# A change to a kernel

A Trainium2 kernel in raw Bass. Each change is traced through the code before it is run; then its result is given, and at the end why.

## The inputs

From the reference program:

~~~python
D_MODEL = 2048
BATCH = 1
SEQ = 256
DEPTH = 1
MIX_WIDTH = D_MODEL
DIFF_WIDTH = MIX_WIDTH // 2
MLA_WIDTH = MIX_WIDTH - DIFF_WIDTH
DH_DIFF = 64
DV_DIFF = 2 * DH_DIFF
H_DIFF = DIFF_WIDTH // DV_DIFF
QK_NOPE = 128
QK_ROPE = 64
QK_HEAD = QK_NOPE + QK_ROPE
V_MLA = 128
H_MLA = MLA_WIDTH // V_MLA
Q_LORA = 512
KV_LORA = 256
ROPE_THETA = 10000.0
D_FF = ((8 * D_MODEL + 3 * 256 - 1) // (3 * 256)) * 256
REL_BUCKETS = 32
REL_MAX_DIST = 128
Q_BLOCK = 128
EPS = 1e-6
Q_DIFF_COLS = H_DIFF * 2 * DH_DIFF
K_DIFF_COLS = H_DIFF * 2 * DH_DIFF
V_DIFF_COLS = H_DIFF * DV_DIFF
IN_COLS = Q_DIFF_COLS + K_DIFF_COLS + V_DIFF_COLS + Q_LORA + KV_LORA + QK_ROPE
CONV_WIDTH = D_MODEL // 2
CONV_K = 3
HEAD_DIM = 128
ATTN_WIDTH = D_MODEL // 2
N_HEADS = ATTN_WIDTH // HEAD_DIM
D_FF_2 = 4 * D_MODEL
BLOCK_Q = 128
SPLIT_SIZES = (CONV_WIDTH, CONV_WIDTH, CONV_WIDTH,
               ATTN_WIDTH, ATTN_WIDTH, ATTN_WIDTH,
               N_HEADS, D_MODEL, D_MODEL)
def setup_inputs(seed=0):
    out = dict(first_inputs(seed))
    for name, value in second_inputs(seed + 1).items():
        if name != "x":
            out[name + "_2"] = value
    return out
def setup_inputs(seed=0):
    import zlib
    import numpy as np
    out = dict(_drawn_inputs(seed))
    spreads = {}
    factors = {'g_norm1': 8.0,
     'g_q_diff': 8.0,
     'g_k_diff': 8.0,
     'lambda_vecs': 8.0,
     'g_subln': 8.0,
     'g_q_a': 8.0,
     'g_kv_a': 8.0,
     'g_q_mla': 8.0,
     'g_k_mla': 8.0,
     'g_norm2': 6.931,
     'g_mix_2': 3.077,
     'b_gate_2': 8.0,
     'g_mlp_2': 15.387,
     'g_final_2': 7.314,
     'b_f_2': 4.275}
    for name, (base, spread) in spreads.items():
        noise = np.random.default_rng([zlib.crc32(name.encode()), seed]).standard_normal(out[name].shape)
        drawn = base * np.exp(spread * noise) if base else spread * noise
        out[name] = __import__('jax').numpy.asarray(drawn.astype(out[name].dtype))
    for name, factor in factors.items():
        out[name] = (out[name] * factor).astype(out[name].dtype)
    return out
~~~

## The kernel

This version passes the check below. Parts that the changes do not touch are left out, as marked.

~~~python
import concourse.bass as bass
from concourse import mybir
from contextlib import ExitStack, contextmanager
import math
import numpy as np
F32 = mybir.dt.float32
F32R = mybir.dt.float32r
ACT = mybir.ActivationFunctionType
ALU = mybir.AluOpType
AX = mybir.AxisListType
P = 128
S = 256
TT = S // P
D = 2048
DC = D // P
NW = 512
UC = 2
DU = 2
# ... lines 19 to 46 left out
NROW1 = sum(k for _, k in ROWS1.values())
NROW2 = sum(k for _, k in ROWS2.values())
# ... lines 49 to 52 left out
NPRO = 32
PRO_RING = 4
GAPS = [0] * 12 + [2 * ((i + 1) * 24 // 39 - i * 24 // 39) for i in range(38)] + [0] * 3 + [2]
LAST_OUT = 2 * len(GAPS) - 1
ORDER = "".join("w" + "a" * g for g in GAPS)
assert len(GAPS) == 54 and sum(GAPS) == 80 - NPRO
# ... lines 59 to 67 left out
WIDE = len(LOAD_OF)
GT2 = PARTS.index("gt2")
assert WIDE == 80 and sum(n for _, _, n in PROLOGUE) == NPRO
S_TURNS = 5
S_STEPS = 4
# ... lines 73 to 95 stand in the diff
    if a < WIDE:
        return [LOAD_OF[a][0]] if last_of_group(a) else []
    return [len(GROUPS) + (a - WIDE) // 4] if a % 4 == 3 else []
def sums_by(a):
    if a < NPRO:
# ... lines 101 to 119 left out
def modulation(u):
    def products(v):
        after = [0, 1] if v == 0 else [v // DU + 1]
        if v == LAST_OUT:
            after = [len(GAPS) - 1]
        elif v % DU or after == [len(GAPS) - 1]:
            after = []
        return [NPRO + LOADS_A.index(k) for j in after if v >= 0 and j < len(LOADS_W) - 1
# ... lines 128 to 133 stand in the diff
    events += [("columns", n) for a in early(u - 1) for n in completed(a)]
    return events + [("part", a) for a in early(u) + products(u)]
def takes_bank(what, n_):
    return what != "part" or (NPRO <= n_ < WIDE and n_ % 2 == 0) or (LEAD <= n_ < NPRO and LOAD_OF[n_][1] == 0)
def banks_of(u):
    return sum(2 if what == "row" else 1 for what, n_ in modulation(u) if takes_bank(what, n_))
def pieces_of(n_):
    kind, k0, n = GROUPS[n_]
    return list(range(k0 // UC, (k0 + n) // UC)) if kind == 1 else []
# ... lines 143 to 145 left out
class Ledger:
# ... lines 147 to 150 left out
    def next(self, kind):
        self.n[kind] = self.n.get(kind, 0) + 1
        return self.value(kind, self.n[kind])
    def value(self, kind, n, times=1):
        if self.i is None or not self.per.get(kind, 0):
            return n
        return n + self.i * (times * self.per[kind])
    def landed(self, ld):
        return self.value("load", 16 * (ld // RAW + 1), 16 // RAW)
    @contextmanager
    def turns(self, i, count, per):
        before = dict(self.n)
        self.i, self.per = i, {"load": per.get("split", 0) // DU, **per}
# ... lines 164 to 169 left out
def build(nc, A, out, scr_bias, scr_x):
    ctx = ExitStack()
    with ctx:
        def sb(name, shape, dt=F32, c=ctx):
            return c.enter_context(nc.sbuf_tensor(name, shape, dt))
        def sem(name):
            return ctx.enter_context(nc.semaphore(name))
        sb("to_line", [P, 96])
        raw = sb("raw", [P, RAW, DU * UC * NW])
        w_hi = sb("w_hi", [P, SPL, UC * NW], F32R)
        w_lo = sb("w_lo", [P, SPL, UC * NW], F32R)
        with ExitStack() as c1:
            xT = sb("xT", [P, DC, S], F32, c1)
            early_mix = sb("early_mix", [P, 2, DU * UC * NW], F32, c1)
        mixT_hi = sb("mixT_hi", [P, DC, S], F32R)
        mixT_lo = sb("mixT_lo", [P, DC, S], F32R)
        with ExitStack() as c1:
            actT_hi = sb("actT_hi", [P, DC, S], F32R, c1)
            actT_lo = sb("actT_lo", [P, DC, S], F32R, c1)
# ... lines 189 to 194 left out
        sb("stretch", [P, 2 * DC * S])
# ... lines 196 to 199 left out
        wide = sb("wide", [P, TT, D])
        work = sb("work", [P, 2, TT * NW])
        stg, sq = work[:, 0, :], work[:, 1, :]
# ... lines 203 to 265 left out
        def mixes1(half_, m, n=1):
# ... lines 267 to 269 left out
        acc = [ctx.enter_context(nc.psum_tensor(f"acc{i}", [P, TT, NW], F32)) for i in range(3)]
        bank = [ctx.enter_context(nc.psum_tensor(f"bank{i}", [P, NW], F32)) for i in range(2)]
# ... lines 272 to 278 left out
        unit_used = sem("unit_used")
# ... lines 280 to 284 left out
        bank_hi = sem("bank_hi")
        tmp_ready = sem("tmp_ready")
        tmp_used = sem("tmp_used")
        stg_ready = sem("stg_ready")
# ... lines 289 to 301 left out
        dch = sem("dch")
# ... lines 303 to 351 left out
        y_ready = sem("y_ready")
        y_scaled = sem("y_scaled")
        y_out = sem("y_out")
        mixed_ready = sem("mixed_ready")
        sums_ready = sem("sums_ready")
# ... lines 357 to 362 stand in the diff
                    -1: [("qkN", 2), ("v", 4)], 0: [("qkT", 2)], 7: [("qk", 1)], 9: [("qkN", 1)], 11: [("qkT", 1)],
                    15: [("qk", 3)], 17: [("qkN", 3)], 19: [("qkT", 3)], 23: [("v", 5)]}.get(v, [])
            w = v - 24
            if w == 7:
                todo.append(("lat0",))
# ... lines 368 to 396 left out
        UNITS = len(SLOTS)
# ... lines 398 to 400 left out
        def _(pe):
            L = Ledger()
            def wait_bank():
# ... lines 404 to 406 left out
                if before:
                    pe.wait_ge(bank_free[b], before if L.i is None else before + L.i * (L.per["bank"] // 2))
# ... lines 409 to 411 left out
            def unit(p, act, k0, first, last, width=NW, todo=()):
                u = L.n.get("unit", 0)
                if first:
# ... lines 415 to 419 left out
                for c in range(UC):
                    for t in range(TT):
                        for s, (x, w) in enumerate(((0, w_hi), (0, w_lo), (1, w_hi))):
                            last_mm = pe.matmul(acc[p][:, t, 0:width], act[x][:, k0 + c, t * P:(t + 1) * P],
                                                w[:, u % SPL, c * NW:c * NW + width],
                                                start=first and c == 0 and s == 0,
                                                stop=last and c == UC - 1 and s == 2)
                last_mm.then_inc(unit_used, 1)
                run(todo)
                modulate()
            opened = [0, 0]
            def part_sums(a):
# ... lines 432 to 442 left out
                begins, ends = (r == 0, r == n_ - 1) if a < NPRO else (a % 2 == 0, a % 2 == 1)
# ... lines 444 to 456 left out
            def part_columns(n_):
                wide_ = n_ < len(GROUPS) and GROUPS[n_][2] == 8
                pe.wait_ge(part_ready, L.value("groups", sums_of(n_), 4))
                b, _ = wait_bank()
# ... lines 461 to 468 left out
            def part_row(n_):
                pe.wait_ge(part_ready, L.value("groups", sums_of(n_), 4))
                for j in range(2):
                    b, _ = wait_bank()
# ... lines 473 to 483 left out
            def modulate():
                for what, n_ in modulation(L.n["unit"] - 1):
                    if what != "part" or n_ < WIDE:
                        {"part": part_sums, "columns": part_columns, "row": part_row}[what](n_)
            ACTT, MIXT = (actT_hi, actT_lo), (mixT_hi, mixT_lo)
# ... lines 489 to 494 left out
            def normT(first=0, last=DC):
                if first == 0:
                    pe.wait_ge(diag_ready, L.next("diag"))
                for k in range(first, last, 2):
                    b, _ = wait_bank()
# ... lines 500 to 505 left out
            def group(p, act, chunks, k0=0, width=NW, at=None, ready=None):
                for j in range(chunks // UC):
                    if ready:
                        ready(j)
                    unit(p, act, k0 + UC * j, j == 0, j == chunks // UC - 1, width)
                    if at and j in at:
                        at[j]()
# ... lines 513 to 516 left out
            def loop(count, per, body):
                with pe.Fori(0, count) as i:
                    with L.turns(i, count, per):
                        body(i)
# ... lines 521 to 524 left out
            def cols_of(a, n):
                pe.wait_ge((rows_in, rows2_in)[a], 16 * (len(ROWS1), len(ROWS2))[a])
                b, _ = wait_bank()
# ... lines 528 to 530 left out
            b, _ = wait_bank()
# ... lines 532 to 534 left out
            def gain_columns():
                pe.wait_ge(gain_in, 16 * 4)
                b, _ = wait_bank()
                pe.matmul(bank[b][:, 0:NW], ones[0:1, :], gains_row[:, 0:NW], start=True, stop=True) \
                    .then_inc(bank_full[b], 1)
            def mirror_chunk(n_):
                pe.wait_ge(bias_in, 16)
                b, _ = wait_bank()
# ... lines 543 to 554 left out
            def qkT(g):
                pe.wait_ge(stg_ready, L.next("stg"))
                for t in range(TT):
                    fills["qk", g, t] = turn(lambda j: stg[:, t * NW + j * P:t * NW + (j + 1) * P], 4)
            def latT(nch):
                pe.wait_ge(stg_ready, L.next("stg"))
# ... lines 561 to 563 left out
            def qkvT(kind, g):
                pe.wait_ge(stg_ready, L.next("stg"))
# ... lines 566 to 640 left out
            for w in range(24, 28):
# ... lines 642 to 650 left out
                for c in range(2):
# ... lines 652 to 656 left out
                    if p == 1:
                        ins.then_inc(unit_used, 1)
# ... lines 659 to 661 left out
                modulate()
            def outputs_taken(h):
                for j in range(UC):
                    taken(fills["out", h + j])
            for u in range(16):
                if u < 4:
                    outputs_taken(UC * u)
                unit((u // 4) % 2, MIXT, UC * (u % 4), u % 4 == 0, u % 4 == 3, todo=window(52 + u) + heads_at(u))
            for g in range(3):
                at = {j: lambda j=j: run(heads_at(16 + j)) for j in range(3)} if g == 0 else None
                group(g % 2, MIXT, 8, k0=8, at=at, ready=(lambda j: outputs_taken(H + UC * j)) if g == 0 else None)
            def group_by_halves(p, act, k0, n):
# ... lines 674 to 676 left out
                for t in range(TT):
                    for j in range(n):
                        if t == 0:
                            pe.wait_ge(lo_ready, L.next("unit"))
                        for c in range(UC):
                            for s, (x, w) in enumerate(((0, w_hi), (0, w_lo), (1, w_hi))):
                                ins = pe.matmul(acc[p][:, t, :], act[x][:, k0 + UC * j + c, t * P:(t + 1) * P],
                                                w[:, (u0 + j) % SPL, c * NW:(c + 1) * NW],
                                                start=j == 0 and c == 0 and s == 0,
                                                stop=j == n - 1 and c == UC - 1 and s == 2)
                        if t == 1:
                            ins.then_inc(unit_used, 1)
# ... lines 689 to 691 left out
            modulate()
# ... lines 693 to 696 left out
            def turn_stage(i=None):
                for k in range(0, 4, 2):
                    turn(lambda j: stg[:, (j % 2) * NW + (k + j // 2) * P:(j % 2) * NW + (k + j // 2 + 1) * P], 4)
            def down(extra, at=None, k0=0, accs=(0, 1)):
                for g in range(4):
                    if g == 0 and extra:
                        extra()
                    group(accs[g % 2], MIXT, 4, k0=k0, at=at(g) if at else None)
            def acc_taken(p):
                m = L.n[("acc", p)]
                L.next(("acc", p))
                pe.wait_ge(acc_free[p], L.value(("acc", p), m))
            def product(dst, x, u, c, first, last):
                for s, (k, w) in enumerate(((0, w_hi), (0, w_lo), (1, w_hi))):
                    ins = pe.matmul(dst, x[k], w[:, u % SPL, c * NW:(c + 1) * NW], start=first and s == 0,
                                    stop=last and s == 2)
                return ins
            def next_slot():
# ... lines 715 to 743 stand in the diff
                    for s, (k, w) in enumerate(((0, w_hi), (0, w_lo), (1, w_hi))):
# ... lines 745 to 758 stand in the diff
                    turn(lambda j: x_res[:, j % 2, (k + j // 2) * P:(k + j // 2 + 1) * P], 4)
            def split_taken():
                n0 = L.n["bank"] - 2
                def f():
                    for n_ in (n0, n0 + 1):
                        m = n_ // 2 + 1
                        pe.wait_ge(bank_free[n_ % 2], m if L.i is None else m + L.i * (L.per["bank"] // 2))
                return f
            group(0, ACTT, DC, at={j: lambda j=j: normT(2 * j + 4, 2 * j + 6) for j in range(6)}, ready=ready)
# ... lines 768 to 789 stand in the diff
            group(0, ACTT, DC)
            group(1, ACTT, DC)
            def last_hidden():
                pe.wait_ge(stg_ready, L.next("stg"))
                turn_stage()
            down(taken_, at=lambda g: {1: last_hidden} if g == 1 else None)
            down(split_taken(), at=lambda g: {1: lambda: x_group(4 + g)} if g else None, k0=4)
            L.n["act"] = F1 // NW
            ready = normed_ready()
            def halfT(k, what):
                src = (sq, stg)[what]
                if k == 0:
                    if what == 0:
                        pe.wait_ge(stg_ready, L.next("stg"))
# ... lines 804 to 807 left out
            for g in range(6):
# ... lines 809 to 817 left out
                group(g % 2, ACTT, DC, at=at, ready=ready if g == 0 else None)
# ... lines 819 to 822 left out
            def forget():
                pe.wait_ge(f_split, 1)
                lgt_wait()
                for k in range(DC):
                    pe.matmul(acc[2][0:2 * H, 0, 0:S], f_both[:, k, :], actT_hi[:, k, :], start=k == 0, stop=False)
                    ins = pe.matmul(acc[2][0:H, 0, 0:S], f_both[:, k, 0:H], actT_lo[:, k, :], start=False,
                                    stop=k == DC - 1)
# ... lines 830 to 850 left out
            for g in range(6):
# ... lines 852 to 854 left out
                group(g % 2, ACTT, DC, at=at)
# ... lines 856 to 920 left out
            pe.wait_ge(mixed_ready, 2 * S_STEPS)
# ... lines 922 to 936 left out
        def _(sp):
            n = [0]
            def load(view, i=None, per=0, width=NW, kind="w"):
# ... lines 940 to 944 left out
                if before:
# ... lines 946 to 949 left out
                    if before[-1] == "w":
                        sem_, m = lo_ready, SPLIT_BY[count - 1]
# ... lines 952 to 957 left out
                    sp.wait_ge(sem_, m if i is None or not step else i * step + m)
# ... lines 959 to 969 left out
            def columns_of(a):
                kind, k0, n_ = GROUPS[LOAD_OF[a][0]]
                r, col, high = LOAD_OF[a][1], kind * D + k0 * P, DC // n_ * P
# ... lines 973 to 987 left out
            def ada(i=None, per=0):
                a = NPRO + LOADS_A.index(n[0])
                if a < WIDE:
                    view, width = columns_of(a)
                    load(view, i, per, width=width, kind="a")
                    return
                r, col = a % 4 * 4 * P, GT2 * D + (a - WIDE) // 4 * NW
                load(A["w_ada"][r:r + 4 * P, bass.ds(col if i is None else i * NW + col, NW)]
                     .rearrange("(k p) n -> p k n", p=P), i, per, kind="a")
            def group(w, row, rows_, col, width=NW, i=None, per=0):
                for r in range(row, row + rows_, 4 * P):
                    load(w[r:r + 4 * P, bass.ds(col, width)].rearrange("(k p) n -> p k n", p=P), i, per, width)
            def loop(count, per, body):
                start = n[0]
                with sp.Fori(0, count) as i:
                    body(i)
                assert n[0] - start == per and per % RAW == 0
                n[0] += (count - 1) * per
            def pairs(w, row, rows_):
                per = rows_ // (4 * P) * 2
                def body(i):
                    for g in range(2):
                        group(w, row, rows_, i * (2 * NW) + g * NW, i=i, per=per)
                loop(D // (2 * NW), per, body)
# ... lines 1012 to 1015 left out
            for _ in range(LEAD):
                early_ada()
            for k0, n_ in SEGMENTS:
                for g in (0, 2, 4):
                    group(A["w_in"], k0 * P, n_ * P, g * NW)
            for g in (1, 3, 5):
                group(A["w_in"], 0, D, g * NW)
            group(A["w_in"], 0, D, LAT)
            group(A["w_in"], 0, D, LAT + NW, width=KV_LORA + ROPE)
            for g in range(4):
                group(A["w_q_b"], 0, Q_LORA, g * 2 * QKH, width=2 * QKH)
            for g in range(2):
                load(A["w_kv_b"][:, g * 2 * NW:(g + 1) * 2 * NW].rearrange("(k p) n -> p k n", p=P), width=2 * NW)
            for row in (0, D // 2):
                for g in range(4):
                    group(A["w_out"], row, D // 2, g * NW)
            def gate_up(col, i=None, per=0):
                group(A["w_gate"], 0, D, col, i=i, per=per)
                group(A["w_up"], 0, D, col, i=i, per=per)
            def down(w, row, i=None, per=0):
# ... lines 1036 to 1048 stand in the diff
                down(A["w_down"], (block_ - 1) * NW)
            gate_up(F1 - NW)
            for block_ in (2, 1):
                down(A["w_down"], F1 - block_ * NW)
            for col in conv_cols:
                group(A["w_in_2"], 0, D, col)
            loop(6, 4, lambda i: group(A["w_in_2"], 0, D, i * NW + 3072, i=i, per=4))
            pairs(A["w_conv_out_2"], 0, D // 2)
            pairs(A["w_attn_out_2"], 0, D // 2)
            def gates(i):
                for g in range(2):
                    if i is None:
# ... lines 1061 to 1066 left out
                    group(A["w_in_2"], 0, D, gcol, i=i, per=8)
            sp.wait_ge(attw_ready, 3 * H)
            gates(None)
            loop(3, 8, gates)
            loop(4, 4, lambda i: group(A["w_mix_out_2"], 0, D, i * NW, i=i, per=4))
            group(A["w_ff1_2"], 0, D, 0)
            def down_of(blocks):
                for g in range(4):
                    for block_ in blocks:
                        load(A["w_ff2_2"][block_ * NW:(block_ + 1) * NW, g * NW:(g + 1) * NW]
                             .rearrange("(k p) n -> p k n", p=P))
            for q in range(F2_PAIRS):
                for r in range(0, D, 4 * P):
                    for block_ in (2 * q + 1, 2 * q + 2):
                        load(A["w_ff1_2"][r:r + 4 * P, block_ * NW:(block_ + 1) * NW]
                             .rearrange("(k p) n -> p k n", p=P))
                down_of((2 * q - 1, 2 * q) if q else (0,))
            group(A["w_ff1_2"], 0, D, F2 - NW)
# ... lines 1085 to 1094 left out
        def _(act):
            L = Ledger()
            def link(ins):
                ins.then_inc(ach, 1)
                act.wait_ge(ach, L.next("ach"))
            def split():
                u = L.n.get("split", 0)
                if u >= UNITS:
                    return
                L.next("split")
                slot = SLOTS[u]
                if slot[0] == "sums":
                    if slot[1] == 1:
                        act.wait_ge(sums_ready, L.next("sums"))
# ... lines 1109 to 1111 left out
                if u >= SPL:
                    act.wait_ge(unit_used, L.value("split", u - SPL + 1))
                if slot[0] == "sums":
# ... lines 1115 to 1131 left out
            def units(n, at=None):
                for j in range(n):
                    unit()
                    if at and j in at:
                        at[j]()
            def sum_ready(ago=0):
                act.wait_ge(unit_used, L.value("unit", L.n["unit"] - ago))
            def next_bank():
# ... lines 1140 to 1142 left out
                act.wait_ge(bank_full[b], m // 2 + 1 if L.i is None else m // 2 + 1 + L.i * (L.per["bank"] // 2))
# ... lines 1144 to 1153 left out
            def bank_hi_to(dst, n=NW):
                b = next_bank()
                L.next("bank_hi")
                act.activation(dst, bank[b][:, 0:n], ACT.Copy).then_inc(bank_hi, 1)
# ... lines 1158 to 1195 left out
            def loop(count, per, body):
                with act.Fori(0, count) as i:
                    with L.turns(i, count, per):
                        body(i)
# ... lines 1200 to 1207 left out
            act.activation(ccol[:, :, 0:1], cols1[:, 0:DC].unsqueeze(2), ACT.Silu).then_inc(c_ready, 1)
            act.wait_ge(x_in, 16)
            x_sums()
            def modulated(q):
                act.wait_ge(mod_ready, 2 * [k0 <= UC * q < k0 + n_ for k0, n_ in SEGMENTS].index(True) + 2)
# ... lines 1213 to 1331 left out
            for u in range(16):
                unit(window(52 + u) + heads_at(u))
                if u % 4 == 3:
                    p, n_ = (u // 4) % 2, u // 4
                    sum_ready()
                    act.activation(wide[:, :, n_ * NW:(n_ + 1) * NW], acc[p][:, :, :], ACT.Copy) \
                        .then_inc(acc_free[p], 1)
            for g in range(4):
# ... lines 1340 to 1343 left out
                if g < 3:
                    units(4, at)
# ... lines 1346 to 1352 left out
            units(2)
# ... lines 1354 to 1364 left out
            def silu_gate(first=False):
                sum_ready()
                if not first:
                    act.wait_ge(stg_ready, L.value("stg", L.n["stg"]))
                act.activation(sq, acc[0][:, :, :].rearrange("p t n -> p (t n)"), ACT.Silu).then_inc(act_ready, 1)
            def hidden_hi(k0=0):
                for k in (k0, k0 + 2):
                    bank_hi_to(mixT_hi[:, k:k + 2, :].rearrange("p k s -> p (k s)"))
            L.n["stg"] = 4 + 2 + 4 + 4
            units(16, {**{j: lambda j=j: scaled2(j + 2) for j in range(6)},
# ... lines 1375 to 1387 stand in the diff
                act.wait_ge(unit_used, L.value("unit", L.n["unit"] - 1))
                act.activation(sq[:, 0:NW], acc[2][:, 0, :], ACT.Copy).then_inc(first_saved, 1)
# ... lines 1390 to 1400 stand in the diff
            units(24, {7: silu_gate, 20: lambda: hidden_hi(4)})
            L.next("stg")
            def x_scaled(g, gain):
                for k in (2 * g, 2 * g + 1):
                    scaled(k, cols2[:, ROWS2[gain][0]:])
            for g in range(4):
                units(2, {0: lambda g=g: group_sums(g - 1), 1: lambda g=g: x_scaled(g - 1, "gmix")} if g else None)
# ... lines 1408 to 1419 left out
            def see_banks(n):
                for _ in range(n):
                    next_bank()
            for g in range(6):
# ... lines 1424 to 1433 left out
                units(8, at)
# ... lines 1435 to 1446 left out
            for g in range(6):
# ... lines 1448 to 1455 left out
                units(8, at)
# ... lines 1457 to 1473 left out
            for u in range(16):
                unit()
                if u % 4 == 3:
                    p = (u // 4) % 2
                    sum_ready()
                    act.activation(wide[:, :, (u // 4) * NW:(u // 4 + 1) * NW], acc[p][:, :, :], ACT.Copy) \
                        .then_inc(acc_free[p], 1)
                run(heads_at(u, 1))
            for g in range(4):
                units(4, {j: lambda j=j: run(heads_at(16 + j, 1)) for j in range(3)} if g == 0 else None)
# ... lines 1484 to 1486 left out
            def gates(i):
                for p in range(2):
                    units(8)
                    act.wait_ge(gb_used, i * 2 + (p + 1))
                    act.activation(stg, stg, ACT.Sigmoid).then_inc(act_ready, 1)
            loop(2, {"unit": 16, "split": 16}, gates)
# ... lines 1493 to 1495 left out
            for g in range(4):
                units(8, {3: lambda g=g: merged_hi(g - 1)} if g else None)
                act.wait_ge(gb_used, 4 + g + 1)
                act.activation(stg, stg, ACT.Sigmoid).then_inc(act_ready, 1)
            for g in range(4):
                units(8, {1: lambda g=g: group_sums(g - 1), 3: lambda g=g: x_scaled(g - 1, "gmlp")} if g else
# ... lines 1502 to 1516 left out
            def up_stage():
                act.wait_ge(up_summed, L.next("up"))
                relu_square(stg, stg)
            def gate_stage():
                act.wait_ge(gate_summed, L.next("gate"))
                relu_square(sq, sq)
            def last_stage():
                sum_ready()
                relu_square(stg, acc[2][:, :, :].rearrange("p t n -> p (t n)"))
            units(8, {0: lambda: group_sums(3), 1: lambda: x_scaled(3, "gmlp")})
            act.wait_ge(r_kept, 2)
            relu_stage()
            hidden_sq()
            L.n["up"] = S_TURNS
            for q in range(F2_PAIRS):
                skip_banks(2)
                k0, at, n = 8 * ((q + 1) % 2), 6 * S_STEPS, 4 if q else 2
                units(at + 4 * n, {at - 5: lambda: save_first(False), at - 1: up_stage, at + 1: gate_stage,
                                   at + (2 * n if q else 3 * n) - 1: lambda: hidden_hi(k0 + 4),
                                   at + (3 * n if q else 4 * n) - 1: lambda: hidden_hi(k0)})
            units(8 + 16, {7: last_stage, 16: lambda: hidden_hi(0)})
            for g in range(4):
                units(2, {0: lambda g=g: group_sums(g - 1)} if g else None)
# ... lines 1540 to 1553 left out
        def _(pool):
            made = {"r": 0, "c": 0}
            def link(ins):
                made["c"] += 1
                ins.then_inc(pch, 1)
                pool.wait_ge(pch, made["c"])
# ... lines 1560 to 1602 left out
                        inv_rms(*sizes[s[0]])
            pool.wait_ge(lgt_full, H)
            pool.wait_ge(o_ready, H)
            pool.dma_start(bf[:, :], A["b_f_2"][0, :].partition_broadcast(P)).then_inc(bf_in, 16)
            pool.dma_start(x_res[:, :, :], A["x"][0, :, :].rearrange("(t p) n -> p t n", p=P)).then_inc(xb_in, 16)
# ... lines 1608 to 1613 stand in the diff
            pool.dma_start(f_raw[:, :, :], A["w_in_2"][:, IN2_F:IN2_F + H].rearrange("(k p) n -> p k n", p=P)) \
                .then_inc(f_in, 16)
            pool.wait_ge(facc_done, 1)
            pool.dma_start(x_res[:, :, :].rearrange("p t n -> p (t n)"), scr_x).then_inc(xb_in, 16)
            inv_rms(D, TT)
            pool.dma_start(grow, A["g_final_2"].partition_broadcast(P)).then_inc(gt_in, 16)
            for _ in range(TT):
                inv_rms(D, 1)
        @block.vector
        def _(dve):
            L = Ledger()
            def link(ins):
                ins.then_inc(dch, 1)
                dve.wait_ge(dch, L.next("dch"))
            def split():
                u = L.n.get("split", 0)
                if u >= UNITS:
                    return
                slot = SLOTS[u]
                n = UC * NW
                if slot[0] == "pair":
                    dve.wait_ge(lo_ready, L.value("split", u - 1))
                    sums(LOADS_W[slot[1]], LOADS_W[slot[3]])
                if slot[0] == "sums":
# ... lines 1638 to 1643 left out
                dve.wait_ge(hi_ready, L.next("split"))
                dve.tensor_tensor(w_lo[:, u % SPL, 0:n], src, w_hi[:, u % SPL, 0:n].bitcast(F32),
                                  ALU.subtract).then_inc(lo_ready, 1)
            def sums(gate, up):
                g0, g1 = (raw[:, gate % RAW, c * NW:(c + 1) * NW] for c in (2, 3))
                u0, u1 = (raw[:, up % RAW, c * NW:(c + 1) * NW] for c in (2, 3))
                t1, t3, t2, t4 = (tsum[:, h, c * NW:(c + 1) * NW] for h in range(2) for c in range(2))
                dve.wait_ge(raw_in[gate % RAW], L.landed(gate))
                dve.wait_ge(raw_in[up % RAW], L.landed(up))
# ... lines 1653 to 1661 left out
            def unit(todo=()):
                split()
# ... lines 1664 to 1670 left out
            def part_products(a):
# ... lines 1672 to 1684 left out
                dve.wait_ge(part_ready, L.value("groups", sums_by(a), 4))
# ... lines 1686 to 1706 left out
            def part_columns(n_):
# ... lines 1708 to 1712 left out
                dst, sums, bias = mcol[:, kind, at_(0)], bank[b][:, 0:width], cols[:, at_(rows_[name][0])]
# ... lines 1714 to 1725 left out
            def part_row(n_):
                for j in range(2):
                    b = next_bank()
                    if n_ < len(GROUPS):
                        dve.wait_ge(gt1_bias, 16)
                        at_ = GROUPS[n_][1] * P + j * NW
                        dst, sums = grow[:, at_:at_ + NW], bank[b][:, :]
                    else:
                        dve.wait_ge(gt2_bias, 16)
                        at_ = (n_ - len(GROUPS)) * NW + j * S
                        dst, sums = grow[:, bass.ds(at_ if L.i is None else L.i * NW + at_, S)], bank[b][:, 0:S]
                    link(dve.tensor_tensor(dst, sums, dst, ALU.add))
                    dve.sem_inc(bank_free[b], 1)
            def units(n, at=None):
                for j in range(n):
                    unit()
                    if at and j in at:
                        at[j]()
            def sum_ready():
                dve.wait_ge(unit_used, L.value("unit", L.n["unit"]))
            def free(p):
                dve.sem_inc(acc_free[p], 1)
            def next_bank():
# ... lines 1749 to 1751 left out
                dve.wait_ge(bank_full[b], m // 2 + 1 if L.i is None else m // 2 + 1 + L.i * (L.per["bank"] // 2))
# ... lines 1753 to 1756 left out
            def bank_lo_to(lo, hi, n=NW):
                b = next_bank()
                dve.wait_ge(bank_hi, L.next("bank_hi"))
# ... lines 1760 to 1778 left out
            ACTT, MIXT = (actT_hi, actT_lo), (mixT_hi, mixT_lo)
# ... lines 1780 to 1820 left out
            def loop(count, per, body):
                with dve.Fori(0, count) as i:
                    with L.turns(i, count, per):
                        body(i)
# ... lines 1825 to 1884 left out
            def qkN(g):
                p = 1 - g // 2
                r = inv_rms()
                dve.tensor_tensor(stg.rearrange("p (a d) -> p a d", d=64),
                                  acc[p][:, :, :].rearrange("p t (a d) -> p (t a) d", d=64),
                                  r[:, 0:16].unsqueeze(2).broadcast_to([P, 16, 64]), ALU.mult).then_inc(stg_ready, 1)
                dve.wait_ge(stg_ready, L.next("stg"))
                free(p)
                inv_rms_used()
            def lat(p, width):
# ... lines 1895 to 1898 left out
                ins.then_inc(stg_ready, 1)
                dve.wait_ge(stg_ready, L.next("stg"))
# ... lines 1901 to 1913 left out
            def qbN(g):
# ... lines 1915 to 1926 left out
                rope(x4, [two(turns_q[:, n_, :, :]) for n_ in range(4)], d4, 4, lambda v: v.rearrange("p (t h d) -> p t h d", t=TT, h=2)) \
                    .then_inc(stg_ready, 1)
# ... lines 1929 to 1934 left out
            def kvbN(g):
# ... lines 1936 to 1944 left out
                ins.then_inc(stg_ready, 1)
                dve.wait_ge(stg_ready, L.next("stg"))
# ... lines 1947 to 2022 left out
            def add_first_half(g):
# ... lines 2024 to 2027 left out
                link(dve.tensor_tensor(x_res[:, :, cols], x_res[:, :, cols], wide[:, :, cols], ALU.add))
            for g in range(3):
# ... lines 2030 to 2033 left out
                units(4, at)
# ... lines 2035 to 2040 left out
            def last_unit():
                split()
# ... lines 2043 to 2061 left out
            split()
            for k in range(0, 4, 2):
                split_tmp_to(ACTT, k)
            def hidden():
                sum_ready()
                dve.tensor_tensor(stg, sq, acc[1][:, :, :].rearrange("p t n -> p (t n)"), ALU.mult) \
                    .then_inc(stg_ready, 1)
                dve.wait_ge(stg_ready, L.next("stg"))
                free(1)
            def gate_taken():
                dve.wait_ge(act_ready, L.next("act"))
                free(0)
            def hidden_lo(k0=0):
                for k in (k0, k0 + 2):
                    bank_lo_to(mixT_lo[:, k:k + 2, :].rearrange("p k s -> p (k s)"),
                               mixT_hi[:, k:k + 2, :].rearrange("p k s -> p (k s)"))
            def add_down(dst, g, p=None):
                p = g % 2 if p is None else p
                sum_ready()
                link(dve.tensor_tensor(dst[:, :, g * NW:(g + 1) * NW], dst[:, :, g * NW:(g + 1) * NW],
                                       acc[p][:, :, :], ALU.add))
                free(p)
            def mix_pair(j, mixes):
                k0 = 4 * j + 2
                dve.wait_ge(tmp_used, L.n["tmp"])
                x5, x7, x6, x3 = (mixed[:, n, :] for n in range(4))
                a11, a12, a21, a22 = (pairT[:, c, t * P:(t + 1) * P] for t in range(TT) for c in range(2))
                link(dve.tensor_tensor(pairT, actT_hi[:, k0:k0 + 2, :].bitcast(F32),
                                       actT_lo[:, k0:k0 + 2, :].bitcast(F32), ALU.add))
                dve.tensor_tensor(x7, a11, a21, ALU.subtract)
                link(dve.tensor_tensor(x5, a22, a21, ALU.subtract))
                link(dve.scalar_tensor_tensor(out=x6, in0=x5, scalar=-1.0, in1=a11, op0=ALU.mult, op1=ALU.subtract))
                link(dve.tensor_tensor(x3, x6, a12, ALU.add))
                src = mixed.rearrange("p n s -> p (n s)")
                hi, lo = (mixes(half_, 4 * j, 4) for half_ in range(2))
# ... lines 2097 to 2121 stand in the diff
                sum_ready()
                dve.wait_ge(first_saved, L.next("first"))
                link(dve.tensor_tensor(halves[0], halves[2], acc[2][:, 1, :], ALU.add))
                free(2)
            def third_sums():
                b7 = next_bank()
                link(dve.tensor_tensor(halves[3], halves[0], bank[b7][:, :], ALU.add))
                dve.sem_inc(bank_free[b7], 1)
                b5 = next_bank()
                dve.tensor_tensor(halves[0], halves[0], bank[b5][:, :], ALU.add)
                link(dve.tensor_tensor(halves[1], halves[3], bank[b5][:, :], ALU.add))
                dve.sem_inc(bank_free[b5], 1)
            def up_sum():
# ... lines 2135 to 2137 left out
                dve.wait_ge(up_summed, L.next("up"))
                free(1)
            def gate_sum():
                sum_ready()
                dve.tensor_tensor(sq, sq, acc[0][:, :, :].rearrange("p t n -> p (t n)"), ALU.add) \
                    .then_inc(gate_summed, 1)
                dve.wait_ge(gate_summed, L.next("gate"))
                free(0)
            def hidden_product():
# ... lines 2147 to 2163 stand in the diff
            def add_gated(g, src):
                cols = slice(g * NW, (g + 1) * NW)
                for t in range(TT):
                    ins = dve.tensor_tensor(wide[:, t, cols], src[:, t, :], grow[:, cols], ALU.mult)
                link(ins)
                if src is not wide_groups[g]:
                    free(g % 2)
                link(dve.tensor_tensor(x_res[:, :, cols], x_res[:, :, cols], wide[:, :, cols], ALU.add))
            wide_groups = [wide[:, :, g * NW:(g + 1) * NW] for g in range(4)]
            at = {9 + g: lambda g=g: add_gated(g, wide_groups[g]) for g in range(4)}
            units(16, {8: gate_taken, **at})
            hidden()
            for last in (False, True):
                for g in range(4):
                    units(2)
                    sum_ready()
                    add_gated(g, acc[g % 2])
                    if last:
                        group_ready()
                    if last and g:
                        x_split(ACTT, g - 1)
                    if not last and g == 1:
                        hidden_lo(4)
            dve.sem_inc(gt_used, 1)
            link(dve.memset(cc[:, :, 0:2], 0.0))
            def conv_prod(p):
                sum_ready()
                dve.tensor_tensor(sq, stg, acc[p][:, :, :].rearrange("p t n -> p (t n)"), ALU.mult) \
                    .then_inc(stg_ready, 1)
                dve.wait_ge(stg_ready, L.next("stg"))
# ... lines 2194 to 2220 left out
            for g in range(6):
                at = {}
                if g == 0:
                    at[1] = lambda: [x_split(ACTT, 3), keep_inv_rms(r_mix, r_mix2)]
# ... lines 2225 to 2307 left out
            def gate(p, n_):
# ... lines 2309 to 2446 left out
~~~

## The check

Each version is built for the chip and then run in the instruction-level simulator with its race detector on. The run must end, and the outputs must be finite and agree with the reference within bounds. A version can fail by a data race, a semaphore race, a deadlock, NaN or inf, wrong values, a read of memory that it has not written, or a refusal by the build. The simulator fills memory that was never written with NaN and refuses most reads of bytes that still belong to an earlier tile. The race detector takes semaphore waits and drains, with what follows from them, as order. Queue order serves between TensorE's matmuls and transposes, except in the row-tile case below; on another engine it does not order a compute instruction's write after an earlier compute instruction's read, whatever the distance. It also counts as data races, when nothing orders them, two engines on one PSUM bank and 32-partition quadrant, reads included; two matmuls from different row tiles of one tiling mode into one bank and quadrant; and two Pool instructions in which different Q7 cores both read or both write the same 16 partitions, the cores being counted from each operand's start partition. A wait on an engine's compute instruction covers its earlier compute instructions. Most reads of SBUF or PSUM bytes last written under another tensor's name are refused, padding included.

## Change 1, to the kernel above

~~~diff
--- before.py
+++ after.py
@@ -73,23 +73,27 @@
 S_SLOTS = 6 * S_STEPS + 8
 F2_PAIRS = F2 // NW // 2 - 1
 F2_LOAD = len(LOADS_W) - 8 * (F2 // NW)
-S_LOADS = [len(GAPS) + 8 + 4 * 12 + 12 * t for t in range(S_TURNS)]
+F1_LOAD = len(GAPS) + 8
+S_LOADS = [F1_LOAD + 12 * t + 4 for t in range(4)]
+S_LOADS += [F1_LOAD + 4 * 12 + 12 * t for t in range(S_TURNS)]
 S_LOADS += [F2_LOAD + 4] + [F2_LOAD + 16 + 16 * q for q in range(F2_PAIRS - 1)]
 def slots():
-    slots_, split_by, w = [], {}, 0
+    slots_, split_by, events, w = [], {}, [], 0
     while w < len(LOADS_W):
         if w not in S_LOADS:
             slots_ += [("half", w, 0), ("half", w, 1)]
+            events += [DU * w, DU * w + 1]
             split_by[w] = len(slots_)
             w += 1
             continue
-        for _ in range(S_STEPS):
+        for _ in range(S_STEPS if w >= F1_LOAD + 4 * 12 else S_STEPS // 2):
             slots_ += [("pair", w, 1, w + 1), ("sums", 1), ("sums", 0), ("quarter", w + 1, 3), ("half", w + 1, 0),
                        ("half", w, 0)]
+            events += [DU * w, DU * w + 1, DU * w + 2, DU * w + 3, None, None]
             split_by[w], split_by[w + 1] = len(slots_), len(slots_) - 1
             w += 2
-    return slots_, split_by
-SLOTS, SPLIT_BY = slots()
+    return slots_, split_by, events
+SLOTS, SPLIT_BY, EVENTS = slots()
 def last_of_group(a):
     return LOAD_OF[a][1] == GROUPS[LOAD_OF[a][0]][2] - 1
 def completed(a):
@@ -128,6 +132,9 @@
                 for k in range(LOADS_W[j] + 1, LOADS_W[j + 1])]
     def early(v):
         return [LEAD + 1 + v] if 0 <= v < NPRO - LEAD - 1 else []
+    u = EVENTS[u]
+    if u is None:
+        return []
     events = [("row", n) for a in products(u - 4) for n in completed(a) if n < len(GROUPS) and GROUPS[n][0] == 2]
     events += [("row" if n >= len(GROUPS) else "columns", n)
                for a in products(u - 2) for n in completed(a) if n >= len(GROUPS) or GROUPS[n][0] != 2]
@@ -357,6 +364,7 @@
         first_saved = sem("first_saved")
         gate_summed = sem("gate_summed")
         up_summed = sem("up_summed")
+        wide_cleared = sem("wide_cleared")
         def window(v):
             todo = {-7: [("mirror", 0)], -6: [("mirror", 1)], -5: [("qk", 0), ("mirror", 2)], -4: [("mirror", 3)],
                     -3: [("mirror", 4), ("qkN", 0), ("qk", 2)], -2: [("mirror", 5), ("qkT", 0)],
@@ -715,29 +723,44 @@
                 u = L.n["unit"]
                 pe.wait_ge(lo_ready, L.next("unit"))
                 return u
-            def strassen(mixes):
+            def strassen(mixes, plain=0):
                 tok = lambda k, t: [a[:, k, t * P:(t + 1) * P] for a in ACTT]
-                for j in range(S_STEPS):
+                def ends(ins):
+                    ins.then_inc(unit_used, 1)
+                    modulate()
+                for j in range(plain):
+                    for p in (0, 1):
+                        if j == 0:
+                            acc_taken(p)
+                        for h in range(DU):
+                            u = next_slot()
+                            for c in range(UC):
+                                for t in range(TT):
+                                    ins = product(acc[p][:, t, :], tok(4 * j + 2 * h + c, t), u, c,
+                                                  j == 0 and h == 0 and c == 0, False)
+                            ends(ins)
+                for j in range(plain, S_STEPS):
                     k0, k1 = 4 * j + 2, 4 * j + 3
                     x5, x7, x6, x3 = [[mixes(half_, 4 * j + n) for half_ in range(2)] for n in range(4)]
-                    first, last = j == 0, j == S_STEPS - 1
+                    opens, first, last = j == plain, j == 0, j == S_STEPS - 1
+                    if opens:
+                        acc_taken(2)
                     if first:
-                        acc_taken(2)
                         acc_taken(0)
                     u = next_slot()
-                    product(acc[2][:, 0, :], tok(k0, 0), u, 0, first, last)
-                    product(acc[0][:, 0, :], tok(k1, 0), u, 1, first, False).then_inc(unit_used, 1)
+                    product(acc[2][:, 0, :], tok(k0, 0), u, 0, opens, last)
+                    ends(product(acc[0][:, 0, :], tok(k1, 0), u, 1, first, False))
                     u = next_slot()
-                    product(acc[2][:, 1, :], x6, u, 0, first, last)
-                    product(acc[0][:, 1, :], tok(k1, 1), u, 1, first, False).then_inc(unit_used, 1)
-                    if first:
+                    product(acc[2][:, 1, :], x6, u, 0, opens, last)
+                    ends(product(acc[0][:, 1, :], tok(k1, 1), u, 1, first, False))
+                    if opens:
                         b7, _ = wait_bank()
                         b5, _ = wait_bank()
                     u = next_slot()
-                    ins = product(bank[b7][:, :], x7, u, 1, first, last)
+                    ins = product(bank[b7][:, :], x7, u, 1, opens, last)
                     if last:
                         ins.then_inc(bank_full[b7], 1)
-                    product(bank[b5][:, :], x5, u, 0, first, last).then_inc(unit_used, 1)
+                    ends(product(bank[b5][:, :], x5, u, 0, opens, last))
                     if first:
                         acc_taken(1)
                     u = next_slot()
@@ -745,14 +768,14 @@
                         ins = pe.matmul(acc[1][:, 0, :], x3[k], w[:, u % SPL, 0:NW], start=first and s == 0, stop=False)
                         if s == 0 and last:
                             ins.then_inc(bank_full[b5], 1)
-                    ins.then_inc(unit_used, 1)
+                    ends(ins)
                     for p in (1, 0):
                         u = next_slot()
                         for c in range(UC):
                             for t in range(TT):
                                 ins = product(acc[p][:, t, :], tok(4 * j + c, t), u, c,
                                               first and c == 0 and p == 1 and t == 1, last and c == 1)
-                        ins.then_inc(unit_used, 1)
+                        ends(ins)
             def x_group(n):
                 pe.wait_ge(xg_ready, n)
                 for k in range(4 * ((n - 1) % 4), 4 * ((n - 1) % 4) + 4, 2):
@@ -768,22 +791,15 @@
             group(1, ACTT, DC)
             pe.wait_ge(stg_ready, L.next("stg"))
             turn_stage()
-            def ffn1(i):
-                taken_ = split_taken()
-                group(0, ACTT, DC)
-                group(1, ACTT, DC)
-                down(taken_)
-                pe.wait_ge(stg_ready, L.next("stg"))
-                turn_stage()
-            turn_ = {"unit": 24, ("acc", 0): 3, ("acc", 1): 3, "stg": 1}
-            loop(3, {**turn_, "bank": 4, "groups": 1, "load": 16}, ffn1)
-            ffn1(None)
             pe.wait_ge(mixed_ready, S_STEPS)
-            def ffn1s(i):
-                strassen(mixes1)
+            def ffn1s(i, plain=0):
+                strassen(mixes1, plain)
                 down(None, accs=(2, 1))
                 pe.wait_ge(stg_ready, L.next("stg"))
                 turn_stage()
+            loop(3, {"unit": S_SLOTS - 4, ("acc", 0): 1, ("acc", 1): 3, ("acc", 2): 3, "stg": 1, "bank": 6, "groups": 1},
+                 lambda i: ffn1s(i, S_STEPS // 2))
+            ffn1s(None, S_STEPS // 2)
             loop(S_TURNS - 1, {"unit": S_SLOTS, ("acc", 0): 1, ("acc", 1): 3, ("acc", 2): 3, "stg": 1, "bank": 4}, ffn1s)
             ffn1s(None)
             taken_ = split_taken()
@@ -1036,13 +1052,7 @@
                 for g in range(4):
                     load(w[bass.ds(row, 4 * P), g * NW:(g + 1) * NW].rearrange("(k p) n -> p k n", p=P), i, per)
             gate_up(0)
-            def ffn1_with_gate2(i):
-                gate_up(i * NW + NW, i, 16)
-                down(A["w_down"], i * NW, i, 16)
-            loop(3, 16, ffn1_with_gate2)
-            gate_up(4 * NW)
-            down(A["w_down"], 3 * NW)
-            for block_ in range(5, 5 + S_TURNS):
+            for block_ in range(1, 5 + S_TURNS):
                 for r in range(0, D, 4 * P):
                     for w in (A["w_gate"], A["w_up"]):
                         load(w[r:r + 4 * P, block_ * NW:(block_ + 1) * NW].rearrange("(k p) n -> p k n", p=P))
@@ -1375,13 +1385,6 @@
                        7: lambda: silu_gate(first=True)})
             L.next("stg")
             hidden_hi()
-            def ffn1(i):
-                units(24, {7: silu_gate})
-                L.next("stg")
-                hidden_hi()
-            turn_ = {"unit": 24, "split": 24, "stg": 1, "bank_hi": 2}
-            loop(3, {**turn_, "bank": 4, "load": 16}, ffn1)
-            ffn1(None)
             def save_first(read=True):
                 if read:
                     act.wait_ge(stg_ready, L.value("stg", L.n["stg"]))
@@ -1390,11 +1393,15 @@
             def silu_sum():
                 act.wait_ge(gate_summed, L.next("gate"))
                 act.activation(sq, sq, ACT.Silu).then_inc(act_ready, 1)
-            def ffn1s(i):
+            def ffn1s(i, plain=0):
                 skip_banks(2)
-                units(S_SLOTS, {6 * S_STEPS - 5: save_first, 6 * S_STEPS: silu_sum})
+                n = 6 * S_STEPS - 2 * plain
+                units(n + 8, {n - 5: save_first, n: silu_sum})
                 L.next("stg")
                 hidden_hi()
+            loop(3, {"unit": S_SLOTS - 4, "split": S_SLOTS - 4, "load": 16, "stg": 1, "bank_hi": 2, "bank": 6, "sums": 2,
+                     "gate": 1}, lambda i: ffn1s(i, S_STEPS // 2))
+            ffn1s(None, S_STEPS // 2)
             loop(S_TURNS - 1, {"unit": S_SLOTS, "split": S_SLOTS, "load": 12, "stg": 1, "bank_hi": 2, "bank": 4,
                                "sums": S_STEPS, "gate": 1}, ffn1s)
             ffn1s(None)
@@ -1608,6 +1615,7 @@
             inv_rms(D, TT)
             pool.wait_ge(xg_ready, 4)
             pool.dma_start(grow, b_ada("gt2").partition_broadcast(P)).then_inc(gt2_bias, 16)
+            pool.memset(wide[:, :, :], 0.0).then_inc(wide_cleared, 1)
             inv_rms(D, TT)
             pool.wait_ge(gt_used, 1)
             pool.dma_start(scr_x, x_res[:, :, :].rearrange("p t n -> p (t n)")).then_inc(x_saved, 16)
@@ -2097,25 +2105,9 @@
                 link(dve.tensor_copy(hi, src))
                 dve.tensor_tensor(lo, src, hi.bitcast(F32), ALU.subtract).then_inc(mixed_ready, 1)
             units(16, {**{j: lambda j=j: split_tmp_to(ACTT, 2 * j + 4) for j in range(6)}, 8: gate_taken,
-                       9: lambda: link(dve.memset(wide[:, :, :], 0.0))})
+                       **{7 + 2 * j: lambda j=j: mix_pair(j, mixes1) for j in range(S_STEPS)}})
+            dve.wait_ge(wide_cleared, 1)
             hidden()
-            hidden_lo()
-            def ffn1(i):
-                units(16, {8: gate_taken})
-                hidden()
-                for g in range(4):
-                    units(2)
-                    add_down(wide, g)
-                hidden_lo()
-            turn_ = {"unit": 24, "split": 24, "act": 1, "stg": 1, "bank_hi": 2}
-            loop(3, {**turn_, "bank": 4, "load": 16, "groups": 1, "dch": 4 + 2 + 12}, ffn1)
-            units(16, {8: gate_taken, **{10 + 2 * j: lambda j=j: mix_pair(j, mixes1) for j in range(3)}})
-            hidden()
-            for g in range(4):
-                units(2)
-                add_down(wide, g)
-                if g == 0:
-                    mix_pair(3, mixes1)
             hidden_lo()
             halves = [v[:, t * NW:(t + 1) * NW] for v in (stg, sq) for t in range(TT)]
             def second_sum():
@@ -2147,17 +2139,21 @@
                 dve.wait_ge(act_ready, L.next("act"))
                 dve.tensor_tensor(stg, sq, stg, ALU.mult).then_inc(stg_ready, 1)
                 L.next("stg")
-            def strassen():
-                at = 6 * S_STEPS
+            def strassen(plain=0):
+                at = 6 * S_STEPS - 2 * plain
                 units(at, {at - 5: second_sum, at - 4: third_sums, at - 2: up_sum, at - 1: gate_sum})
-            def ffn1s(i):
-                strassen()
+            def ffn1s(i, plain=0):
+                strassen(plain)
                 for g in range(4):
                     units(2)
                     add_down(wide, g, (2, 1)[g % 2])
                     if g == 0:
                         hidden_product()
                 hidden_lo()
+            loop(3, {"unit": S_SLOTS - 4, "split": S_SLOTS - 4, "load": 16, "act": 1, "stg": 1, "bank_hi": 2, "bank": 6,
+                     "dch": 4 + 3 + 2 * 2 + 12 + 2, "first": 1, "gate": 1, "up": 1, "groups": 1},
+                 lambda i: ffn1s(i, S_STEPS // 2))
+            ffn1s(None, S_STEPS // 2)
             loop(S_TURNS - 1, {"unit": S_SLOTS, "split": S_SLOTS, "load": 12, "act": 1, "stg": 1, "bank_hi": 2, "bank": 4,
                                "dch": 4 + 3 + 2 * S_STEPS, "first": 1, "gate": 1, "up": 1}, ffn1s)
             ffn1s(None)
~~~

### Trace

1. The hunks in order.
 - Slot tables: `F1_LOAD` is added, S_LOADS gains four entries, the early ones get S_STEPS // 2 pairs, and `EVENTS` is new.
 - `modulation`: maps the unit through EVENTS.
 - Semaphore `wide_cleared` is new.
 - PE `strassen(mixes, plain)`: plain steps into acc[0] and acc[1]; `modulate()` after every unit; `opens` governs acc[2], b7 and b5.
 - PE turns: ffn1 removed, a loop of 3 plus one static turn added.
 - SP: loads of blocks 1 to 4 become static and interleaved.
 - ACT: ffn1 removed, `n = 6 * S_STEPS - 2 * plain`.
 - Pool: memset of `wide`.
 - DVE: mix_pair moves into block 0, the `wide` memset goes, and new ledger periods appear.

2. Do the slots match the loads? F1_LOAD = 54 + 8 = 62. Turn 0 loads gate/up alternately as 62 to 69 and down as 70 to 73. S_LOADS begins 66, 78, 90, 102, then 110, 122 and so on. Loads 62 to 65 give 8 half units, pairs (66,67) and (68,69) give 12, and 70 to 73 give 8. The total is 28 = S_SLOTS - 4. Load 110 satisfies `w >= F1_LOAD + 48`, so it takes four steps. Block 4 (98 to 109) ends exactly at 110. The tables agree with the new SP order.

3. Does the plain code multiply the right weights? Units 0 to 3 hold gate h0, gate h1, up h0, up h1. PE runs `for p in (0, 1)` and `for h in range(DU)` with chunk `4 * j + 2 * h + c`: chunks 0 to 3 for j=0, 4 to 7 for j=1. Start is true only for j=0, h=0, c=0, s=0, once for each t; each `acc[p][:, t, :]` is one 2 KiB bank. Later steps see `first` false, so they add. In step j=2, `opens` starts acc[2], b7 and b5, whose sums cover steps 2 and 3 only. The final additions combine these with the plain sums in acc[0] and acc[1]. The algebra holds.

4. Accumulator counts. acc[0] is taken once. acc[1] is taken once plus twice in down; acc[2] once at `opens` plus twice. Periods 1, 3, 3 match. DVE frees acc[0] in gate_sum, acc[1] in up_sum and two add_downs, acc[2] in second_sum and two add_downs. In the first turn the earlier frees of acc[0] and acc[1] are gate_taken and hidden. No cycle appears: taking acc[1] at unit 0 waits only for the previous add_down, whose products are already issued.

5. Reading points. With plain=2, n=20. Units 14 and 15 finish acc[2], 16 finishes b7 and b5, 17 signals b5, 18 is up and 19 is gate. second_sum and save_first come at 15, third_sums at 16, up_sum at 18, gate_sum at 19. The same distances hold for n=24.

6. Ledger periods. Per turn the banks are two for b7/b5, two for turn_stage and two for a gate-two row: 6. The dch links are 4 add_down, 1 second_sum, 2 third_sums, 2 steps times 2, the 12 carried from the old loop, and 2 for part_row: 25, as written. ACT has sums 2 and gate 1. Load 16 with RAW = 4 (consistent with the periods 16 and 12) gives four landings per ring slot, 64 counts. PE drops its load period; is that used? `modulate` there skips parts with n_ >= WIDE, and part_row waits part_ready through "groups" and its banks through "bank", which are kept.

7. Are modulation events lost or doubled? A half emits 2w and 2w+1; a pair emits 2w to 2w+3 and two None. Every event number occurs once, advancing by 24 per turn, so the lookbacks of 2 and 4 stay valid. PE previously did not modulate inside strassen; `ends` now does, so all three queues can agree.

8. Can a row event fall while b7 and b5 are open? PE opens them before unit 10 and DVE returns them at unit 16. A row at event offsets 10 to 14 would make PE wait for a bank it holds, which would hang. The placement of the last `a` load of each four stands in lines left out. Spread evenly over twelve weight loads, the last would follow the twelfth, with its product at offset 20 and row at 22, in down; placed near the start it would precede unit 10. The printed lines do not put it inside the window, so no failure follows.

9. Ring order with pairs: load 69 can reuse 66's slot, which `SPLIT_BY` frees at the end of the first pair, before the second pair's split. Gate and up of one pair stand at most a few positions apart. An `a` slot is released by its own event. This causes stalls but no visible cycle; the exact wait for an `a` slot is left out.

10. mix_pair now runs at 7, 9, 11, 13. split_tmp_to at 0 to 5 writes chunks 4 to 15; the latest needed is 14 and 15. Key 8 stays gate_taken, so no key is overwritten. mixed_ready still reaches 4 before PE's first turn. The next `mixed` write follows a linked pairT add, whose completion wait covers the preceding unlinked lo subtraction. The address behind mixes1 is left out; whether it had an earlier tenant live at block 0 cannot be settled.

11. The clearing of `wide`. Pool executes inv_rms, waits `xg_ready` 4, and then memsets SBUF, which is legal for GpSimd. The residual additions that read `wide` are linked, and the fourth group signals after them. Could ACT still use it for sums? The preceding inv_rms appears to need the sums first, though its wait is unseen. DVE waits `wide_cleared` 1 before `hidden`, hence before the first add_down. Pool needs nothing from DVE beyond that point to get there.

12. Removed split_taken in turns 1 to 4: does `down(None)` read unfinished mixT? b7 and b5 each wait for their bank's previous release, covering both turn_stage banks, and the lo split precedes that release. Both waits come before down, so mixT is ready. Conversely hidden_hi rewrites mixT only after the turned banks that follow down.

13. Weighing: slots, counts, starts and waits all close. The riskiest new access is Pool's write of `wide`, closed by `pool.wait_ge(xg_ready, 4)` before it and `dve.wait_ge(wide_cleared, 1)` after it. What remains is the hidden row placement (a hang) and hidden overlays (a race). The forecast is a pass.

Verdict before the run: it passes the check (chance of passing: 69 in 100).

### Result

The version failed with a data race.

~~~text
RaceCondition: Single-core race (core 0)
READ(work) without proper synchronization with prior op WRITE(work) which is DVE instruction #1636, but this READ is only synchronized with DVE instructions through #1632.
Prior Instruction I-19959 : DVE TensorTensor wait:S[bank_full0]>=123 out=[dt.float32@work_set:[[2048, 128], [1, 512]]] in=[dt.float32@work_set:[[2048, 128], [1, 512]], dt.float32@bank0_set:[[512, 128], [1, 512]]] op=AluOpType.add 
Current Instruction I-15354 : ACT Activation wait:S[up_summed]>=6 out=[dt.float32@work_set:[[2048, 128], [1, 512]]] in=[dt.float32@work_set:[[2048, 128], [1, 512]], 0, dt.float32@kpe_set+64:[[128, 128], [1, 1]], 0] func=ActivationFunctionType.Relu 
~~~

## Trying a fix

The message sets ACT's Relu, which reads `work` after waiting for `up_summed` 6, against DVE #1636, which adds `bank0` into `work`; the ACT read is ordered only after DVE instructions through #1632. The Relu is likely `relu_square(stg, stg)` in `up_stage`, and the DVE write a line of `third_sums`. ACT takes no up count in the first network, so `L.n["up"] = S_TURNS` seeds 5 and the first `up_stage` asks for 6. Each DVE turn there signals `up_summed` once. The change adds a loop of 3 and one static turn: 4 + 5 = 9 signals. Count 6 is thus reached turns earlier; this sum is the tenth. The repair must raise ACT's seed to 9. The printed `gate` and `first` counts advance through `L.next` and their loop periods, so they need no such seed.

~~~diff
--- before.py
+++ after.py
@@ -1535,5 +1535,5 @@
             relu_stage()
             hidden_sq()
-            L.n["up"] = S_TURNS
+            L.n["up"] = 4 + S_TURNS
             for q in range(F2_PAIRS):
                 skip_banks(2)
~~~

With the seed at 9, the first `up_stage` waits for 10, the signal of the `up_sum` that follows `third_sums` in its own turn, and later turns count on from there. DVE issues that signal without needing this ACT result, so no cycle arises. No space or other count changes. The remaining risk is a later fault hidden by this race, or wrong values at the end; the run had already passed the changed turns, so a pass is likely. Chance of passing: 90 in 100.

The patched version passed the check.

The pass confirms that ACT's seed of 9 removes the reported race and leaves no other fault that the check finds; the patched version was not run on a chip. It cures the fault: each `up_stage` again waits for the `up_sum` of its own turn. No part of the change is given up, and the wait adds only the order that the read needs. The try names the two blamed lines as likely, since the message gives no source line. The increment in `up_sum`, the body of `relu_square` and the DVE calls of the second network stand in lines left out; one signal a turn is read from `L.next("up")` and the period `"up": 1`, and the pass agrees with that count.

## Why change 1 failed

A wait for at least a count orders only the increments up to that count; the check takes such waits, with what follows from them, as order. Before the change five `strassen` turns came first, so 6 was the increment of the first later turn. A chip would be exposed too: the Trainium skill's architecture page calls unsynchronised concurrent access a real hazard, and an in-place ReLU may act on partial sums.

The trace in hindsight. Step 6 stopped short. It recounted the periods in the changed loops and passed ACT with "ACT has sums 2 and gate 1", without asking where ACT's `up` count comes from. None of the changed ACT loops carries `up`, because the count is used in the later `up_stage`, behind a seed that the diff does not touch. Setting that seed beside the number of DVE `strassen` turns would have shown the gap.

Step 13 then claimed that "slots, counts, starts and waits all close". That is false: the wait in `up_stage` did not close, and no step had visited it. Step 4 placed the taking of acc[1] at unit 0; in the plain steps `acc_taken(1)` comes when `p` is 1, before unit 2, which does not touch this race. The points left open in steps 8 and 10 are not what the message reports, and the patched version passed without a change to either.

To carry over. When a change alters how many turns increment a semaphore, search the unchanged later code on every engine for hand-set counts of it, whether literals or ledger seeds such as `L.n["up"] = S_TURNS`, and check that each wait that follows from one still names the increment that its access needs.
